# A change to a kernel

A Trainium2 kernel in Tile. Each change is traced through the code before it is run; then its result is given, and at the end why.

## The reference

~~~python
import jax, jax.numpy as jnp
from jax import lax
import numpy as np
D_MODEL = 1024
BATCH = 1
SEQ = 128
DEPTH = 1
DEC_BATCH = 1
DEC_SEQ = 512
PAST_LEN = 128
GRID_W = 64
N_HEADS = 16
N_KV_HEADS = 4
HEAD_DIM = 64
ATT_WIDTH = N_HEADS * HEAD_DIM
KV_WIDTH = N_KV_HEADS * HEAD_DIM
CONV_WIDTH = D_MODEL
CONV_K = 3
D_FF = 2816
Q_BLOCK = 128
ROPE_THETA = 10000.0
AXIS_DIM = HEAD_DIM // 2
N_ADA = 6
EPS = 1e-6
IN_SPLITS = (ATT_WIDTH, KV_WIDTH, KV_WIDTH, CONV_WIDTH, CONV_WIDTH, CONV_WIDTH, D_MODEL, D_MODEL)
IN_WIDTH = 3 * CONV_WIDTH + ATT_WIDTH + 2 * KV_WIDTH + 2 * D_MODEL
kernel_name = "hybrid_diffusion_prefix_gqa_shortconv_step"
def rms_norm(x, g):
    xf = x.astype(jnp.float32)
    y = xf * lax.rsqrt(jnp.mean(xf * xf, axis=-1, keepdims=True) + EPS)
    return (y * g.astype(jnp.float32)).astype(x.dtype)
def dwconv3(x, w):
    xp = jnp.pad(x, ((0, 0), (1, 1), (0, 0)))
    return w[0] * xp[:, :-2] + w[1] * xp[:, 1:-1] + w[2] * xp[:, 2:]
def axial_rope_tables(n):
    rows = n // GRID_W
    row = jnp.repeat(jnp.arange(rows, dtype=jnp.float32), GRID_W)
    col = jnp.tile(jnp.arange(GRID_W, dtype=jnp.float32), rows)
    inv = jnp.power(ROPE_THETA, -jnp.arange(0, AXIS_DIM, 2, dtype=jnp.float32) / AXIS_DIM)
    ang_r = row[:, None] * inv[None, :]
    ang_c = col[:, None] * inv[None, :]
    return (jnp.cos(ang_r), jnp.sin(ang_r), jnp.cos(ang_c), jnp.sin(ang_c))
def _rotate(xh, cos, sin):
    half = xh.shape[-1] // 2
    x1, x2 = xh[..., :half], xh[..., half:]
    c = cos[None, :, None, :]
    s = sin[None, :, None, :]
    return jnp.concatenate([x1 * c - x2 * s, x1 * s + x2 * c], axis=-1)
def apply_axial_rope(x, tabs):
    cr, sr, cc, sc = tabs
    xf = x.astype(jnp.float32)
    out = jnp.concatenate([_rotate(xf[..., :AXIS_DIM], cr, sr), _rotate(xf[..., AXIS_DIM:], cc, sc)], axis=-1)
    return out.astype(x.dtype)
def block_attention(q, k, v):
    B, N, H, D = q.shape
    KV = k.shape[2]
    G = H // KV
    qb_len = Q_BLOCK if N % Q_BLOCK == 0 else N
    nb = N // qb_len
    scale = D ** -0.5
    qb = q.reshape(B, nb, qb_len, KV, G, D).transpose(1, 0, 2, 3, 4, 5)
    def one_block(qblk):
        s = jnp.einsum('bqkgd,btkd->bkgqt', qblk, k).astype(jnp.float32) * scale
        p = jax.nn.softmax(s, axis=-1).astype(v.dtype)
        return jnp.einsum('bkgqt,btkd->bqkgd', p, v)
    o = lax.map(one_block, qb)
    return o.transpose(1, 0, 2, 3, 4, 5).reshape(B, N, H * D)
def mixer(u, p, rope_tabs, ctx_k, ctx_v):
    B, N, _ = u.shape
    z = u @ p["w_in"]
    idx = np.cumsum(np.array(IN_SPLITS))[:-1].tolist()
    q, k, v, b_gate, c_gate, x_in, g_att, g_conv = jnp.split(z, idx, axis=-1)
    q = rms_norm(q.reshape(B, N, N_HEADS, HEAD_DIM), p["q_norm"])
    k = rms_norm(k.reshape(B, N, N_KV_HEADS, HEAD_DIM), p["k_norm"])
    v = v.reshape(B, N, N_KV_HEADS, HEAD_DIM)
    if rope_tabs is None:
        q_used, keys, vals = q, k, v
    else:
        q_used = apply_axial_rope(q, rope_tabs)
        keys = jnp.concatenate([ctx_k.astype(k.dtype), apply_axial_rope(k, rope_tabs)], axis=1)
        vals = jnp.concatenate([ctx_v.astype(v.dtype), v], axis=1)
    att = block_attention(q_used, keys, vals) @ p["w_att_out"]
    conv = (b_gate * dwconv3(c_gate * x_in, p["conv_w"])) @ p["w_conv_out"]
    merged = jax.nn.sigmoid(g_att) * att + jax.nn.sigmoid(g_conv) * conv
    return merged @ p["w_o"], k, v
def conv_ffn(u, p):
    up = dwconv3(u @ p["w_up"], p["conv_ffn"])
    g, val = jnp.split(up, 2, axis=-1)
    return (jax.nn.silu(g) * val) @ p["w_down"]
def trunk_layer(h, ada, p, rope_tabs, ctx_k, ctx_v):
    sh1, sc1, g1, sh2, sc2, g2 = jnp.split(ada, N_ADA, axis=-1)
    u = rms_norm(h, p["g_pre1"]) * (1 + sc1) + sh1
    mo, k, v = mixer(u, p, rope_tabs, ctx_k, ctx_v)
    h = h + g1 * rms_norm(mo, p["g_post1"])
    u = rms_norm(h, p["g_pre2"]) * (1 + sc2) + sh2
    h = h + g2 * rms_norm(conv_ffn(u, p), p["g_post2"])
    return h, k, v
def setup_inputs(seed: int = 0) -> dict:
    key = jax.random.key(seed)
    ks = jax.random.split(key, 24)
    f32 = jnp.float32
    nrm = lambda k, shape, s: (jax.random.normal(k, shape, f32) * s)
    gain = lambda k, shape: 1.0 + 0.05 * jax.random.normal(k, shape, f32)
    return {
        "x_prompt": nrm(ks[0], (BATCH, SEQ, D_MODEL), 1.0),
        "x_sample": nrm(ks[1], (DEC_BATCH, DEC_SEQ, D_MODEL), 1.0),
        "cache_k": nrm(ks[2], (DEC_BATCH, DEPTH, PAST_LEN, N_KV_HEADS, HEAD_DIM), 1.0),
        "cache_v": nrm(ks[3], (DEC_BATCH, DEPTH, PAST_LEN, N_KV_HEADS, HEAD_DIM), 1.0),
        "c": nrm(ks[4], (DEC_BATCH, D_MODEL), 1.0),
        "c_ctx": nrm(ks[5], (D_MODEL,), 1.0),
        "w_ada": nrm(ks[6], (DEPTH, D_MODEL, N_ADA * D_MODEL), 0.5 * D_MODEL ** -0.5),
        "b_ada": nrm(ks[7], (DEPTH, N_ADA * D_MODEL), 0.01),
        "g_pre1": gain(ks[8], (DEPTH, D_MODEL)),
        "g_post1": gain(ks[9], (DEPTH, D_MODEL)),
        "g_pre2": gain(ks[10], (DEPTH, D_MODEL)),
        "g_post2": gain(ks[11], (DEPTH, D_MODEL)),
        "w_in": nrm(ks[12], (DEPTH, D_MODEL, IN_WIDTH), D_MODEL ** -0.5),
        "q_norm": gain(ks[13], (DEPTH, HEAD_DIM)),
        "k_norm": gain(ks[14], (DEPTH, HEAD_DIM)),
        "w_att_out": nrm(ks[15], (DEPTH, ATT_WIDTH, D_MODEL), ATT_WIDTH ** -0.5),
        "conv_w": nrm(ks[16], (DEPTH, CONV_K, CONV_WIDTH), CONV_K ** -0.5),
        "w_conv_out": nrm(ks[17], (DEPTH, CONV_WIDTH, D_MODEL), CONV_WIDTH ** -0.5),
        "w_o": nrm(ks[18], (DEPTH, D_MODEL, D_MODEL), D_MODEL ** -0.5),
        "w_up": nrm(ks[19], (DEPTH, D_MODEL, 2 * D_FF), D_MODEL ** -0.5),
        "conv_ffn": nrm(ks[20], (DEPTH, CONV_K, 2 * D_FF), CONV_K ** -0.5),
        "w_down": nrm(ks[21], (DEPTH, D_FF, D_MODEL), D_FF ** -0.5),
    }
def reference(x_prompt, x_sample, cache_k, cache_v, c, c_ctx, w_ada, b_ada, g_pre1, g_post1, g_pre2, g_post2,
              w_in, q_norm, k_norm, w_att_out, conv_w, w_conv_out, w_o, w_up, conv_ffn, w_down):
    rope_tabs = axial_rope_tables(x_sample.shape[1])
    h_p = x_prompt
    h_s = x_sample
    new_ks = []
    new_vs = []
    for i in range(DEPTH):
        p = {
            "g_pre1": g_pre1[i], "g_post1": g_post1[i], "g_pre2": g_pre2[i], "g_post2": g_post2[i],
            "w_in": w_in[i], "q_norm": q_norm[i], "k_norm": k_norm[i], "w_att_out": w_att_out[i],
            "conv_w": conv_w[i], "w_conv_out": w_conv_out[i], "w_o": w_o[i],
            "w_up": w_up[i], "conv_ffn": conv_ffn[i], "w_down": w_down[i],
        }
        ada_ctx = (jax.nn.silu(c_ctx) @ w_ada[i] + b_ada[i])[None, None, :]
        ada_lat = (jax.nn.silu(c) @ w_ada[i] + b_ada[i])[:, None, :]
        h_p, k_ctx, v_ctx = trunk_layer(h_p, ada_ctx, p, None, None, None)
        new_ks.append(k_ctx)
        new_vs.append(v_ctx)
        h_s, _, _ = trunk_layer(h_s, ada_lat, p, rope_tabs, cache_k[:, i], cache_v[:, i])
    new_k = jnp.stack(new_ks, axis=1)
    new_v = jnp.stack(new_vs, axis=1)
    return (h_p, h_s, new_k, new_v)
_drawn_inputs = setup_inputs
def setup_inputs(seed=0):
    import zlib
    import numpy as np
    out = dict(_drawn_inputs(seed))
    spreads = {}
    factors = {'cache_k': 8.0,
     'cache_v': 8.0,
     'b_ada': 3.529,
     'g_post1': 3.463,
     'g_pre2': 2.903,
     'g_post2': 3.943,
     'q_norm': 8.0}
    for name, (base, spread) in spreads.items():
        noise = np.random.default_rng([zlib.crc32(name.encode()), seed]).standard_normal(out[name].shape)
        drawn = base * np.exp(spread * noise) if base else spread * noise
        out[name] = __import__('jax').numpy.asarray(drawn.astype(out[name].dtype))
    for name, factor in factors.items():
        out[name] = (out[name] * factor).astype(out[name].dtype)
    return out
~~~

## The kernel

This version passes the check below. Parts that the changes do not touch are left out, as marked.

~~~python
import math
import re
from contextlib import ExitStack
import numpy as np
import concourse.bass as bass
import concourse.tile as tile
from concourse import mybir
from concourse.masks import make_identity
from concourse._compat import with_exitstack
F32 = mybir.dt.float32
F32R = mybir.dt.float32r
F16 = mybir.dt.float16
BF16 = mybir.dt.bfloat16
I32 = mybir.dt.int32
AF = mybir.ActivationFunctionType
ALU = mybir.AluOpType
AX = mybir.AxisListType
D = 1024
KT = 8
NCTX = 128
NTOK = 640
# ... lines 22 to 27 left out
HALF = NTOK // 2
NCOL = 644
NACT = NCOL - 2
# ... lines 31 to 37 left out
BLKS = ((0, 320), (320, 640))
# ... lines 39 to 66 left out
647a0 633a1 283a 279a1 266a11 284b 642a0 280a 648a1 643a 653a20 267a 915a 268a0 651a 908a 644a4 269a 649a 608a0 654a 659a 655a
622a 270a 909a 650a0 656a4 259a3 660a 271a 661a1 285a 657a 910b 260a0 286a 665a 623a0 658a3 261a 662a2 272a2 624a 671a21 287a0
625a 663a 288a2 626a 273a2 289a 634a1 919a 677a 290a 664a2 295a0 678a 635a2 672a 679a0 291a 296a 274a 673a 636a 685a10 637a 683a
674a3 638a 297a 691a 680a0 298a 681a 692a 675a 693a1 292a1 299a21 676a5 694a1 703a20 686a 300a 301a1 293a3 302a 666a0 695a 687a
682a1 709a 688a4 697a 294a 652a 710a 303a 704a 696a2 711a0 689a 308a1 667a0 304a 705a 668a 717a01 690a3 669a 715a 712a2 670a
309a 706a3 723a 713a 310a 724a 707a 725a1 311a 718a 714a0 726a0 305a0 735a21 312a12 306a1 727a 719a 307a 708a4 684a0 314a0 741a
720a1 313a 742a 721a 698a 743a0 728a1 736a 744a4 749a01 729a 699a1 315a 745a 722a5 737a 700a 321a1 750a 738a2 322a 755a 316a
# ... lines 74 to 84 stand in the diff
POOL_WAY = "11111111111111111111111101111100"
def rope_tables():
    n, gw, axis = 512, 64, 32
# ... lines 88 to 90 left out
    inv = np.power(np.float32(10000.0), -np.arange(0, axis, 2, dtype=np.float32) / np.float32(axis)).astype(np.float32)
# ... lines 92 to 101 left out
def trunk_layer(ctx, tc, x_prompt, x_sample, cache_k, cache_v, c, c_ctx, w_ada, b_ada, g_pre1, g_post1, g_pre2,
# ... lines 103 to 105 left out
    V, S, G, PE = nc.vector, nc.scalar, nc.gpsimd, nc.tensor
# ... lines 107 to 115 left out
    const = ctx.enter_context(tc.tile_pool(name="const", bufs=1))
    wp = ctx.enter_context(tc.tile_pool(name="wp", bufs=3))
    ra = ctx.enter_context(tc.tile_pool(name="ra", bufs=1))
# ... lines 119 to 125 left out
    def nm(s):
        cnt[0] += 1
        return f"{s}_{cnt[0]}"
    def region(pool, tag, shape, dtype, name):
        return pool.tile([128] + shape, dtype, tag=tag, name=name)
    class Halves:
        def __init__(self, n, dtype, name):
            self.shape, self.dtype, self.name, self.tiles = [4, n], dtype, name, {}
        def half(self, i):
            if i not in self.tiles:
                self.tiles[i] = region(ra, f"r2{'ab'[i]}", self.shape, self.dtype, self.name + "ab"[i])
            return self.tiles[i]
        def at(self, k, n=None):
            x = self.half(k // 4)
            return x[:, k % 4, :] if n is None else x[:, k % 4:k % 4 + n, :]
# ... lines 141 to 150 left out
    state = {"next": 0, "raw": [], "cut": [], "limit": 10}
    def raw_tile():
        return wp.tile([128, 1024], F32, tag="raw", name=nm("raw"), bufs=3)
    class Unit:
        def __init__(self, parts, n):
            self.parts, self.n = parts, n
        def at(self, k, c0=0, cols=None):
            a = k * self.n + c0
            return tuple(x[:, a:a + (self.n if cols is None else cols)] for x in self.parts)
    def split(raw):
        n = raw.shape[1]
        hi = wp.tile([128, 1024], F32R, tag="whi", name=nm("whi"), bufs=3)
        lo = wp.tile([128, 1024], F32R, tag="wlo", name=nm("wlo"), bufs=3)
        S.activation(hi[:, :n], raw, AF.Copy)
        V.tensor_tensor(out=lo[:, :n], in0=raw, in1=hi[:, :n].bitcast(F32), op=ALU.subtract)
        return hi, lo
    halves = []
    def fetch(i):
        while len(state["raw"]) < min(i, len(units), state["limit"]):
            w, k0, nk, c0, n = units[len(state["raw"])]
            if nk * n > 512:
                raw = raw_tile()
            else:
                if not halves:
                    raw = raw_tile()
                    halves.extend([raw[:, 512:1024], raw[:, 0:512]])
                raw = halves.pop()
            nc.sync.dma_start(raw[:, :nk * n].rearrange("p (k c) -> p k c", c=n),
                              w[k0 * 128:(k0 + nk) * 128, c0:c0 + n].rearrange("(k p) c -> p k c", p=128))
            state["raw"].append(raw)
    def cut_upto(m):
        while len(state["cut"]) < min(m, len(units), state["limit"]):
            w, k0, nk, c0, n = units[len(state["cut"])]
            raw = state["raw"][len(state["cut"])]
            state["cut"].append(Unit(split(raw[:, :nk * n]), n))
    def next_unit():
        i = state["next"]
        state["next"] += 1
        fetch(i + 3)
        cut_upto(i + 2)
        return state["cut"][i]
    def mm3(out, ah, al, bh, bl, start, stop):
        PE.matmul(out, ah, bh, start=start, stop=False)
        PE.matmul(out, ah, bl, start=False, stop=False)
        PE.matmul(out, al, bh, start=False, stop=stop)
    def gemm_block(out, unit, xh, xl, blk):
        b0, b1 = BLKS[blk]
# ... lines 198 to 200 left out
    def gemm(xh, xl):
        unit, out = next_unit(), ps2()
        for blk in range(2):
# ... lines 204 to 210 left out
    V.reduce_sum(sel2.rearrange("p (a c) -> p a c", a=2), ident.rearrange("p (a h c) -> p a c h", a=2, h=2)[:, :, 0:2, :], axis=AX.X)
    mhalf = const.tile([128, 8], F32, name="mhalf")
    G.memset(mhalf, -0.5)
    s32 = const.tile([128, 32 * KT + 30], F32, name="s32")
    G.memset(s32, 0.0)
    svec = s32[:, 0:32 * KT].rearrange("p (k c) -> p k c", c=32)
    feat = const.tile([128, 104], F32, name="feat")
# ... lines 218 to 223 stand in the diff
    sht = dp.tile([12, 128], F32, name="sht")
    hd = dp.tile([NT, 128, D], F32, name="hd")
    actd = dp.tile([NJ, 128, NACT], F32, name="actd")
    actl = dp.tile([NJ, 128, NACT], F32, name="actl")
    UH = region(ra, "r0", [KT, NTOK], F32R, "UH")
    UL = region(ra, "r1", [KT, NTOK], F32R, "UL")
# ... lines 230 to 232 left out
        G.tensor_scalar(out=var, in0=ssq, scalar1=inv, scalar2=EPS, op0=ALU.mult, op1=ALU.add)
        G.tensor_tensor(out=r, in0=var, in1=mhalf[:, :n], op=ALU.pow)
# ... lines 235 to 237 left out
    def ada_mm(out, raw, row=0, start=True, stop=True):
# ... lines 239 to 261 left out
        V.tensor_tensor(out=mod[:, 1, :, 0:nf], in0=p[:, 16:16 + 2 * nf].rearrange("p (f r) -> p r f", r=2),
                        in1=feat[:, F_B + 3 * KT:F_B + 3 * KT + nf].unsqueeze(1).broadcast_to((128, 2, nf)), op=ALU.add)
    def gate_load(raw, kind, k, c0=0):
# ... lines 265 to 285 left out
        V.tensor_tensor(out=out, in0=p, in1=vec[:, 0, :], op=ALU.add)
        V.scalar_tensor_tensor(out=out, in0=out, scalar=D ** 0.5, in1=vec[:, 1, :], op0=ALU.mult, op1=ALU.mult)
# ... lines 288 to 292 left out
    gp = gates.enter_context(tc.tile_pool(name="gp", bufs=1, side="right"))
    gate0 = gp.tile([128, NTOK], F32, name="gate0")
# ... lines 295 to 298 left out
    with tc.tile_pool(name="pro", bufs=2) as pro, tc.manual_schedule(engines={mybir.EngineType.SP}):
# ... lines 300 to 482 left out
        whi, wlo = (wp.tile([128, 1024], F32R, tag=x, name=nm(x), bufs=3)[:, 0:512] for x in ("whi", "wlo"))
        raw = state["raw"][0][:, 0:512]
# ... lines 485 to 522 left out
        for f in range(2, KT):
# ... lines 524 to 565 left out
            if f == KT - 2:
# ... lines 567 to 570 left out
                ptr = ps1()
                PE.transpose(ptr[:, 0:32], rows2, ident[0:32, 0:32])
                V.tensor_copy(feat[:, 72:104], ptr[:, 0:32])
# ... lines 574 to 581 stand in the diff
    class Work:
        def __init__(self, name, eng, do, after, rooms):
            self.name, self.ways, self.after, self.rooms, self.done = name, [(eng, do)], [a for a in after if a is not None], rooms, False
            for r in rooms:
                r.left += 1
    def mm3_loose(out, ah, al, bh, bl, start, stop):
# ... lines 588 to 593 stand in the diff
        return works[-1]
    def also(w, eng, do):
        w.ways.append((eng, do))
# ... lines 597 to 619 left out
    with tc.tile_pool(name="att", bufs=1) as at:
        def slots(tag, n, shape, dtype=F32):
# ... lines 622 to 624 left out
        NE, NP_, NT_, NZ, NX, NF, NQ = 2, 5, 6, 3, 3, 3, 4
        ES, PS, PT = slots("E", NE, [NTOK]), slots("P", NP_, [2 * NTOK], F16), slots("PT", NT_, [10, 128], F16)
        ZS, XS, FS, QS = slots("Z", NZ, [260]), slots("X", NX, [256]), slots("QF", NF, [256]), slots("QT", NQ, [2, 2, 128], F32R)
        rq = at.tile([128, NKV * NT, 4], F32, name="rq")
        rk = at.tile([128, NT, 4], F32, name="rk")
        ssqs = at.tile([128, 4, 4], F32, name="ssqs")
        marks = at.tile([128, 8, 12], F32, name="marks")
# ... lines 632 to 639 stand in the diff
        for z in ZS:
            V.memset(z.rearrange("p (h d) -> p h d", h=4)[:, :, HD:HD + 1], EPS)
        VH = VV.rearrange("p s c -> p (s c)").bitcast(F16).rearrange("p (w s c) -> p w s c", w=2, s=6)
        held = {}
        def area(i):
            if i not in held:
                held[i] = ps.tile([128, 1024], F32, tag=f"s2{i}", name=nm("s2"), bufs=1)
# ... lines 647 to 656 left out
        ANY = [(("B", 6),), (("B", 7),)] + AREAS
        def at_bank(room, n=512):
            return bank_of(room.at[0][1])[:, 0:n]
        def area_of(room):
            return area(room.at[0][1] // 2)
        def slot(xs, room):
            return xs[room.at[0][1]]
        def heads(x):
            return x.rearrange("p (h d) -> p h d", d=HD)
        loaded, cut_of, users_of, raw_users = {}, {}, {}, {}
        ring = []
        def load(key, pos):
            after = [w for w in raw_users.get(ring[-3], ())] if len(ring) >= 3 else []
            def do():
                state["limit"] = key[1] + 1
                fetch(key[1] + 1)
            ring.append(key)
            loaded[key] = work(f"load {key}", "SP", do, after)
        def cut(u, pos, early=True):
            made = {}
# ... lines 677 to 686 stand in the diff
            ls = [also(work(f"lo {u}", "DVE", lambda a=a: lo(a, a + 512), [h]), "POOL",
                       lambda a=a: lo(a, a + 512, G)) for a in (0, 512)]
            cut_of[u] = h
            cut_lo[u] = ls
            raw_users["u", u] = ls
        cut_lo = {}
# ... lines 693 to 704 left out
        def turned_rows(name, t, i, src, room, out, orooms, dst, pos, after, double=None):
# ... lines 706 to 718 left out
            sums = work(f"{name} sum", "DVE",
# ... lines 720 to 739 left out
        for t in range(NT):
# ... lines 741 to 758 left out
            c0 = 0 if t == 0 else t * 128
# ... lines 760 to 766 left out
        pv_ = Room(ANY)
        squares, rooms_q = [], []
        for i in range(3):
            vz = Room(any_of("P", NP_))
            rooms_q.append(vz)
            def square(i=i, vz=vz):
                S.activation(slot(PS, vz).bitcast(BF16)[:, 0:512].rearrange("p (s c) -> p s c", s=2), VV[:, 2 * i:2 * i + 2, :], AF.Square)
# ... lines 774 to 785 stand in the diff
            p = at_bank(pu_, 8)
            for g in range(NKV):
                for h in range(2):
# ... lines 789 to 795 stand in the diff
            rooms_v.append(rv)
            def tmp(rv=rv):
                return slot(PS, rv).bitcast(F32)[:, 0:512].rearrange("p (s c) -> p s c", s=2)
# ... lines 799 to 801 left out
            scaled.append(also(work(f"v scale {i}", "POOL", lambda f=vscale: f(G), [vr, sv], [rv]), "DVE",
# ... lines 803 to 820 left out
        def q_tile(g, t):
            n0 = first_step(g, t)
            pos = n0 - 4.0 if n0 >= 4 else -18 + 2 * t if t < 3 else -8.0 + 2 * (t - 3)
            pz = Room(banks(6, 7) if g else ANY)
# ... lines 825 to 862 left out
        outs = {}
        exps_all, schain = [], []
        for n, (g, t, pi) in enumerate(steps):
# ... lines 866 to 969 left out
            if pi in (None, 1):
# ... lines 971 to 973 left out
                xr = Room(any_of("X", NX))
                def spread(pvr=pvr, xr=xr):
                    S.activation(slot(XS, xr), at_bank(pvr)[:, 256:512], AF.Copy)
                def whole(pvr=pvr, u=u, xr=xr):
                    p = at_bank(pvr, 256)
                    V.scalar_tensor_tensor(out=p, in0=p, scalar=u, in1=slot(XS, xr), op0=ALU.mult, op1=ALU.mult)
                def ah(g=g, t=t, src=src):
# ... lines 981 to 987 stand in the diff
                work(f"AL{n}", "DVE", al, [a], [pvr])
        for u in (16, 17, 18):
            load_next(("u", u))
            cut(u, {16: 25, 17: 27, 18: 33}[u])
        load_next(None)
        glast = None
        for blk in range(3):
            pz = Room(banks(6, 7))
            c0, c1 = 256 * blk, min(256 * blk + 256, NTOK)
            for c in range(4):
                def gate(c=c, c0=c0, c1=c1, pz=pz):
# ... lines 999 to 1008 stand in the diff
            for c in range(4):
                def gate(c=c, b0=b0, b1=b1):
                    for k in (2 * c, 2 * c + 1):
                        mm3_loose(area_of(g1)[:, OFF + b0:OFF + b1], *state["cut"][17].at(k), UH[:, k, b0:b1], UL[:, k, b0:b1], k == 0, k == KT - 1)
                glast = work(f"gate1 {blk}.{c}", "PE", gate, cut_lo[17] + [glast] + scored, [g1])
                users_of.setdefault(17, []).append(glast)
# ... lines 1015 to 1022 left out
    rb = ctx.enter_context(tc.tile_pool(name="rb", bufs=1))
    MA = region(rb, "r4", [KT, NTOK], F32, "MA")
    S.activation(MA[:, KT - 2, :], gate0, AF.Sigmoid)
    gates.close()
    sm_ = ctx.enter_context(tc.tile_pool(name="sm", bufs=2))
    S.activation(MA[:, KT - 1, :], gate1[:, OFF:OFF + NTOK], AF.Sigmoid)
    single.close()
    pools = [ctx.enter_context(tc.tile_pool(name="pa", bufs=1, side="right", space=bass.MemoryType.PSUM))]
    def bank(i):
        if i >= 2 and len(pools) == 1:
            early.close()
            pools.append(ctx.enter_context(tc.tile_pool(name="pb", bufs=1, space=bass.MemoryType.PSUM)))
        return pools[i >= 2].tile([128, 512], F32, tag=f"b{i}", name=nm(f"b{i}"))
    cut, raws, pair, TT = {}, {}, {}, {}
    def hi_of(key, raw, to=None):
        n = raw.shape[1]
        if to is None:
            to = tuple(wp.tile([128, 1024], F32R, tag=x, name=nm(x), bufs=3)[:, :n] for x in ("whi", "wlo"))
        cut[key] = (raw, *to)
        S.activation(to[0], raw, AF.Copy)
    def lo_of(key):
        raw, hi, lo = cut[key]
        V.tensor_tensor(out=lo, in0=raw, in1=hi.bitcast(F32), op=ALU.subtract)
    def block(out, key, half, right, start, stop):
        _, hi, lo = cut[key]
        wh, wl = (y[:, half * 512:half * 512 + 512] for y in (hi, lo))
        th, tl = TT[right]
        for k in range(4):
            ws = slice(k * 128, (k + 1) * 128)
            for n, (p, q) in enumerate(((wh, th), (wh, tl), (wl, th))):
                PE.matmul(out, p[:, ws], q[:, k, :], start=start and k == 0 and n == 0, stop=stop and k == 3 and n == 2,
                          skip_group_check=True)
    def temp(tag):
        return sm_.tile([128, HALF], F32, tag=tag, name=nm(tag), bufs=1)
# ... lines 1057 to 1060 left out
        V.tensor_tensor(out=dst, in0=pair[j][b], in1=pair.pop((j, tag)), op=ALU.add)
    def minus(out, a, b):
        V.tensor_tensor(out=out, in0=a, in1=b, op=ALU.subtract)
    def minus_both(out, a, b):
        V.scalar_tensor_tensor(out=out, in0=a, scalar=-1.0, in1=b, op0=ALU.mult, op1=ALU.subtract)
    RIGHT = {"A11": "B11", "A12": "B21", "S2": "T2", "S1": "T1", "S3": "T3", "S4": "B22", "A22": "T4"}
    PLACE = {"A11": (0, 0), "A12": (0, 1), "S1": (1, 0), "S2": (1, 1), "S3": (2, 0), "S4": (2, 1), "A22": (3, 0)}
    HT = NTOK // 2
    WA = rb.tile([128, 4 * NTOK], F32, tag="r7a", name="WA")
    WB = rb.tile([128, 3328], F32, tag="r7b", name="WB")
    MS = WB[:, 2 * NTOK:2 * NTOK + 2048]
    ROWS = [WA[:, i * NTOK:(i + 1) * NTOK] for i in range(4)] + [WB[:, i * NTOK:(i + 1) * NTOK] for i in range(4)]
    for i in range(2):
        for h in range(2):
            TT[f"wB{i + 1}{h + 1}"] = tuple(x[:, 4 * i:4 * i + 4, h * HT:(h + 1) * HT] for x in (UH, UL))
    SHARED = {"r5a": ("T1", "T2"), "r5b": ("T3", "T4"), "r6a": ("B11", "B21"), "r6b": ("B22",)}
    fp16s = {}
# ... lines 1078 to 1091 stand in the diff
    def whole(out, name):
        hi, lo = TT["w" + name]
        V.tensor_tensor(out=out, in0=hi.bitcast(F32), in1=lo.bitcast(F32), op=ALU.add)
    def right_of(name, x):
        tag = next(t for t, names in SHARED.items() if name in names)
# ... lines 1097 to 1100 left out
        hi, lo = TT["m" + name] = (z[:, 0], z[:, 1])
        S.activation(hi, x, AF.Copy, scale=C1)
        V.scalar_tensor_tensor(out=lo, in0=x, scalar=C1, in1=hi, op0=ALU.mult, op1=ALU.subtract)
    making = [
        [lambda: whole(Xa, "B11"), lambda: whole(Xb, "B12")], [lambda: whole(Xc, "B22"), lambda: whole(Xd, "B21")],
        [lambda: right_of("B11", Xa), lambda: minus(Xa, Xa, Xb), lambda: right_of("T1", Xa)],
# ... lines 1107 to 1116 stand in the diff
        return outs
    PAIRS = [("GA", i) for i in range(1, 4)] + [(x, i) for i in range(4) for x in "CXB"] + [("GC", i) for i in range(4)]
    NP = len(PAIRS)
    AT = {"GA": O_GA, "C": O_C, "X": O_X, "B": O_B, "GC": O_GC}
    ROWS_OF = {"C": 0, "X": 1, "B": 2}
# ... lines 1122 to 1132 left out
        raw = raws[key] = raw_tile()
# ... lines 1134 to 1158 left out
        G.tensor_scalar(out=unscale(m), in0=dscale(m), scalar1=C1, scalar2=None, op0=ALU.mult)
        G.tensor_tensor(out=unscale(m), in0=unscale(m), in1=MINUS, op=ALU.pow)
# ... lines 1161 to 1164 left out
    def msums(m):
        a1, a2 = raws["m", m, 0], raws["m", m, 1]
# ... lines 1167 to 1177 left out
            parts16[m, part // 2] = [wp.tile([128, 2, 1024], F16, tag=x, name=nm(x), bufs=3) for x in ("whi", "wlo")]
        to = tuple(x[:, part % 2, :n] for x in parts16[m, part // 2])
        cut["m", m, part] = (src, *to)
        S.activation(to[0], src, AF.Copy, scale=dscale(m))
    def mlo(m, part):
        raw, hi, lo = cut["m", m, part]
        V.scalar_tensor_tensor(out=lo, in0=raw, scalar=dscale(m), in1=hi, op0=ALU.mult, op1=ALU.subtract)
# ... lines 1185 to 1190 left out
        full = [bank((3 * m + i) % 8) for i in range(3)]
# ... lines 1192 to 1251 left out
    def times(out, a, b, sign=1.0):
        if isinstance(sign, float) and sign == 1.0:
            V.tensor_tensor(out=out, in0=a, in1=b, op=ALU.mult)
        else:
            V.scalar_tensor_tensor(out=out, in0=a, scalar=sign, in1=b, op0=ALU.mult, op1=ALU.mult)
    acc = WB[:, 3200:3328]
    lent_ada = rb.tile([128, 2, 1024], F32, tag="r6b", name="ada")
# ... lines 1259 to 1265 stand in the diff
        if j == 0:
            for i, x in enumerate((scsh[:, :, 0:2], scsh[:, :, 2:4])):
                S.activation(scal[:, 72 + 16 * 0:88].rearrange("p (k c) -> p k c", c=2), x, AF.Square, scale=(8.0 * 2 ** 2.5, 2 ** 0.5)[i],
                             accum_out=(SSQ, C1INV)[i])
        elif j == 1:
            p = bank(4)
            total_of(p, [SSQ, C1INV])
            scale_of(C1, p)
        elif j == 4:
            for m in range(3):
                mload(m)
        elif j == 6:
            msquare(0)
        elif j == 7:
# ... lines 1280 to 1285 left out
            mlo(0, 0)
            adds[1]()
# ... lines 1288 to 1299 stand in the diff
            shift_fold(acc, bank((2 * j + 4) % 8))
    BH = Halves(NTOK, F32R, "BH")
    BL = region(ra, "r3", [KT, NTOK], F32R, "BL")
# ... lines 1303 to 1310 left out
        S.activation(x, x, AF.Sigmoid, scale=unscale(m, sign))
# ... lines 1312 to 1337 left out
        V.tensor_tensor(out=mod[:, 1, :, 2:8], in0=p[:, 0:12].rearrange("p (r f) -> p r f", r=2),
                        in1=feat[:, b:b + 6].unsqueeze(1).broadcast_to((128, 2, 6)), op=ALU.add)
    turned_shift = []
    gate_load(xraw, 3, 0, 256)
    for m, (x, i) in enumerate(PAIRS):
# ... lines 1343 to 1345 left out
        before = PAIRS[m - 1] if m else (None, None)
        if before[0] in ("GA", "GC"):
# ... lines 1348 to 1376 left out
        for slot in (2, 4, 5):
            if (m, slot) in SHIFTS:
                also(slot, shift_add, SHIFTS[m, slot])
        if m == NP - 1:
            also(3, lambda: turned_shift.append(shift_rows()))
        mix(m, ex)
    MH = [region(rb, f"r5{x}", [4, NTOK], F32R, f"MH{x}") for x in "ab"]
    ML = [region(rb, f"r6{x}", [4, NTOK], F32R, f"ML{x}") for x in "ab"]
    units += [(w_o, 2 * q, 2, 0, 512) for q in range(4)]
    mix_last(NP - 1)
    sigma(ROWS[6], NP - 1)
    sigma(ROWS[7], NP - 1, -1)
    S.activation(scal[:, 88:89], mhalf[:, 0:1], AF.Silu)
    GA0, GA1 = (region(ra, f"r{i}", [5, D], F32, f"GA{i}") for i in range(2))
    gaccs, gvec = [[GA0[:, i, :]] for i in range(2)], GA0[:, 4, :].rearrange("p (i c) -> p i c", i=2)
    graws = [GA1[:, k % 2, :] for k in range(KT)]
    saccs, sraws = [[GA0[:, 2 + i, :]] for i in range(2)], [GA1[:, 2 + k % 3, :] for k in range(KT)]
    def scale_load(k):
# ... lines 1395 to 1406 left out
    for j in range(KT):
# ... lines 1408 to 1423 left out
        _, hi, lo = cut["v", j]
        outs = plain_gemm(j + 2, hi, lo, BH, BL)
# ... lines 1426 to 1428 left out
        for h, (out, (b0, b1)) in enumerate(zip(outs, BLKS)):
# ... lines 1430 to 1432 left out
        V.tensor_tensor(out=sg, in0=sg, in1=MA[:, j, :], op=ALU.add)
# ... lines 1434 to 1466 left out
        V.tensor_tensor(out=TT[name][1][:, :, a:b], in0=QUAD[src][:, :, a:b], in1=TT[name][0][:, :, a:b], op=ALU.subtract)
# ... lines 1468 to 1483 left out
        V.tensor_scalar(out=neg, in0=neg, scalar1=-1.0, scalar2=None, op0=ALU.mult)
# ... lines 1485 to 1488 left out
        G.tensor_scalar(out=ssq[t][:, 0:1], in0=ssq[t][:, 0:1], scalar1=D * EPS, scalar2=None, op0=ALU.add)
    def scaled(t, i):
        cs = slice(i * 512, (i + 1) * 512)
        V.tensor_tensor(out=TX[:, 2 + t % 2, cs], in0=(PA, PB)[i][t], in1=WR[:, 1 if t == 0 else 0, cs], op=ALU.mult)
# ... lines 1493 to 1498 left out
        G.tensor_tensor(out=r, in0=r, in1=mhalf[:, 0:1], op=ALU.pow)
# ... lines 1500 to 1504 left out
        V.scalar_tensor_tensor(out=h, in0=TX[:, 2 + t % 2, :], scalar=roots[t], in1=h, op0=ALU.mult, op1=ALU.add)
# ... lines 1506 to 1510 left out
        V.tensor_scalar(out=TX[:, t % 2, :], in0=WR[:, 2 + t % 3, :], scalar1=roots[t], scalar2=None, op0=ALU.mult)
# ... lines 1512 to 1537 left out
    C2, SSQ2 = scal2[:, 56:57], scal2[:, 59:60]
# ... lines 1539 to 1548 left out
    def up_hi(key, raw, d, to=None):
        n = raw.shape[1]
        if to is None:
            to = tuple(wp.tile([128, 2, 1024], F16, tag=x, name=nm(x), bufs=3)[:, 0, :n] for x in ("whi", "wlo"))
        cut[key] = (raw, *to, d)
        S.activation(to[0], raw, AF.Copy, scale=d)
    def up_lo(key):
        raw, hi, lo, d = cut[key]
        V.scalar_tensor_tensor(out=lo, in0=raw, scalar=d, in1=hi, op0=ALU.mult, op1=ALU.subtract)
        cut[key] = (raw, hi, lo)
    def up_square(raw, out):
        S.activation(spare["T1"].bitcast(BF16)[:, 0:raw.shape[1]], raw, AF.Square, accum_out=out)
    def pair_square(j):
        up_square(raws[j].rearrange("p i c -> p (i c)"), SSQ2)
    def pair_scaled(j, p):
        scale_of(up_scale(j), p)
        u = up_unscale(j)
        G.tensor_scalar(out=u, in0=up_scale(j), scalar1=C2, scalar2=None, op0=ALU.mult)
        G.tensor_tensor(out=u, in0=u, in1=MIN2[:, 0:1], op=ALU.pow)
        w = cffn.rearrange("p (d i j) -> p d i j", d=3, i=2)[:, :, :, j]
        G.tensor_scalar(out=w, in0=w, scalar1=u, scalar2=None, op0=ALU.mult)
# ... lines 1570 to 1577 left out
        G.tensor_scalar(out=u, in0=d, scalar1=C2, scalar2=None, op0=ALU.mult)
        G.tensor_tensor(out=u, in0=u, in1=MIN2, op=ALU.pow)
        G.tensor_tensor(out=u[:, 1:2], in0=u[:, 1:2], in1=MIN2[:, 0:1], op=ALU.mult)
# ... lines 1581 to 1598 left out
    def plain(j, tok, i, step):
        if step == 0:
            plain_out[j, tok, i] = bank(PLAIN_BANKS[j, tok, i])[:, 0:HALF]
        block(plain_out[j, tok, i], (j, i), step, f"B{step + 1}{tok + 1}", step == 0, step == 1)
# ... lines 1603 to 1609 left out
        a21, a11, a12 = r[:, 0:512], r[:, 1024:1536], r[:, 1536:2048]
# ... lines 1611 to 1642 left out
        V.tensor_tensor(out=ys[0], in0=ys[0], in1=ys[1], op=ALU.mult)
# ... lines 1644 to 1646 left out
        ys, parts = acts(j)
        S.activation(parts[0], ys[0], AF.Copy)
    def act_lo(j):
        ys, parts = acts(j)
        V.tensor_tensor(out=parts[1], in0=ys[0], in1=parts[0].bitcast(F32), op=ALU.subtract)
# ... lines 1652 to 1958 left out
    plain(1, 0, 1, 0)
    plain_copy(0, 0, 0)
    plain_copy(0, 0, 1)
    adds[1]()
    plain(1, 0, 1, 1)
    plain_copy(1, 0, 0)
    pair_square(2)
    adds[2]()
    plain(0, 1, 0, 0)
    plain_copy(1, 0, 1)
    adds[3]()
    plain(0, 1, 0, 1)
    plain_copy(0, 1, 0)
    right_hi("T2", "22")
    p = bank(0)
    total_of(p, [SSQ2])
    pair_scaled(2, p)
    right_lo("T2", "22")
    plain(0, 1, 1, 0)
    adds = sums(2)
    adds[0]()
    adds[1]()
    plain(0, 1, 1, 1)
    plain_copy(0, 1, 1)
    right_hi("T1", "11")
    right_lo("T1", "11")
    up_hi((2, 0), left(2, 0), up_scale(2))
    plain(1, 1, 0, 0)
    up_lo((2, 0))
    up_hi((2, 1), left(2, 1), up_scale(2))
    plain(1, 1, 0, 1)
    plain_copy(1, 1, 0)
    up_lo((2, 1))
# ... lines 1992 to 1994 left out
    plain(1, 1, 1, 0)
# ... lines 1996 to 2009 left out
    AL, AH = [A0[:, i, :] for i in range(3)], [A0[:, 3, :], A1[:, 0, :], A1[:, 1, :]]
# ... lines 2011 to 2259 left out
def kernel(**inputs):
# ... lines 2261 to 2270 left out
    for name, a in arrays.items():
        args.append(nc.dram_tensor(name, a.shape, _mybir.dt.from_np(a.dtype), kind="ExternalInput").ap())
    for i, (shape, dtype) in enumerate(_OUTS):
        dt = _mybir.dt.from_np(_np.dtype(dtype))
        args.append(nc.dram_tensor(f"out_{i}_dram", shape, dt, kind="ExternalOutput").ap())
# ... lines 2276 to 2279 left out
~~~

## The check

Each version is built for the chip and then run in the instruction-level simulator with its race detector on. The run must end, and the outputs must be finite and agree with the reference within bounds. A version can fail by a data race, a semaphore race, a deadlock, NaN or inf, wrong values, a read of memory that it has not written, or a refusal by the build. The simulator fills memory that was never written with NaN and refuses most reads of bytes that still belong to an earlier tile. Tile gives a tile its slot at its first write; tiles of one tag take their slots in the order in which the code first writes them, while other ready work may be reordered; a deadlock over slots is found when the kernel is built.

## Change 1, to the kernel above

~~~diff
--- before.py
+++ after.py
@@ -74,11 +74,11 @@
 751a 746a2 323a 739a 752a3 317a 324a 756a 747a 701a 753a 757a1 767a2 740a3 702a 327a2 716a0 758a0 768a 759a 328a 769a 325a00
 779a01 754a0 761a 329a 326b 318a1 780a 730a 319a0 760a4 771a1 330a 320a 781a 772a 334a1 785a 782a4 331a4 335a 773a1 332a2 786a
 770a 783a 787a 336a 333a 912a 337a 791a 784a5 793a02 340a1 914a 788a2 338a22 913b 916a 799a 762a1 339a 731a1 800a 732a 801a0
-917b 748a 789a 733a 341a 802a3 790a0 918b 811a21 734a 794a 763a0 342a 920a0 764a 795a 817a 921a 803a 765a 796a0 818a 812a 922a
+  748a 789a 733a 341a 802a3 790a0   811a21 734a 794a 763a0 342a 920a0 764a 795a 817a 921a 803a 765a 796a0 818a 812a 922a
 819a1 797a 923a 343a 804a4 813a 766a 825a10 805a 924a 823a 814a1 798a2 774a1 820a4 831a 821a 344a0 832a 815a 833a0 826a 816a3
 345a3 843a20 834a2 346a 827a 835a 792a0 822a1 849a 775a2 828a3 850a 776a 806a 851a1 836a0 829a 777a 844a 857a01 807a1 852a0 778a
 808a 830a5 845a 925a1 853a 863a 809a 926a 846a1 864a 810a 858a 865a0 927a 854a2 837a 855a 928a 859a 847a 930a0 860a4 869a 848a4
-875a12 929a 861a 866a2 824a1 867a 881a 882a 876a 838a 883a 862a1 877a 931a 868a3 878a3 887a 932a 839a0 879a 884a0 933a 889a01
+875a12 929a 917a 918a 861a 866a2 824a1 867a 881a 882a 876a 838a 883a 862a1 877a 931a 868a3 878a3 887a 932a 839a0 879a 884a0 933a 889a01
 880a0 885a 934a 840a 856a0 841a 895a 886a5 896a 842a 935a2 897a 890a 898a1 936a 891a 899a 937a 892a4 901a 900a2 938a 943a 893a
 939a 894a4 940a 870a 888a1 871a2 872a 902a 873a 874a 941a 903a1 904a 942a 905a 906a
 """
@@ -218,6 +218,20 @@
     F_B, F_PRE1, F_PRE2, F_CONV = 16, 64, 72, 80
     scsh = const.tile([128, KT, 4], F32, name="scsh")
     mod = const.tile([128, 2, 2, KT], F32, name="mod")
+    ones16 = const.tile([128, 128], BF16, name="ones16")
+    G.memset(ones16, 1.0)
+    attc = const.tile([128, 8], F32, name="attc")
+    AD, AU = [[attc[:, 2 * a + j % 2:2 * a + j % 2 + 1] for j in range(KT)] for a in range(2)]
+    ASSQ, AG, AGS, AMINUS = (attc[:, 4 + i:5 + i] for i in range(4))
+    G.memset(AMINUS, -1.0)
+    MAGIC = float(0x5f3759df + (14 << 23))
+    def total_of(p, sums, c=400):
+        for i, a in enumerate(sums):
+            PE.matmul(p[:, c:c + 1], ones16, a.bitcast(BF16)[:, 1:2], start=i == 0, stop=i == len(sums) - 1, skip_group_check=True)
+    def root_bits(out, x):
+        V.tensor_scalar(out=out.bitcast(I32), in0=x.bitcast(I32), scalar1=-0.5, scalar2=MAGIC, op0=ALU.mult, op1=ALU.add)
+    def scale_of(out, p, c=400):
+        root_bits(out, p[:, c:c + out.shape[1]])
     ones = const.tile([128, 32], F32, name="ones")
     G.memset(ones, 1.0)
     bct = dp.tile([32, 128], F32, name="bct")
@@ -574,8 +588,8 @@
                 V.tensor_scalar(out=feat[:, F_PRE2:F_PRE2 + KT], in0=feat[:, F_PRE2:F_PRE2 + KT], scalar1=D ** 0.5, scalar2=None,
                                 op0=ALU.mult)
         state["next"] = KT
-    AH = Halves(NTOK, F32R, "AH")
-    AL = region(ra, "r3", [KT, NTOK], F32R, "AL")
+    AH = Halves(NTOK, F16, "AH")
+    AL = region(ra, "r3", [KT, NTOK], F16, "AL")
     class Room:
         def __init__(self, places, at=None):
             self.places, self.at, self.left = places, at, 0
@@ -588,6 +602,23 @@
         for n, (a, b) in enumerate(((ah, bh), (ah, bl), (al, bh))):
             PE.matmul(out, a, b, start=start and n == 0, stop=stop and n == 2, skip_group_check=True)
     SHIFT = 15
+    UA = 18
+    att_parts = {}
+    def att_square(j, raw):
+        parts = [wp.tile([128, 2, 1024], F16, tag=x, name=nm(x), bufs=3) for x in ("whi", "wlo")]
+        att_parts[j] = (raw, parts[0][:, 0, :], parts[1][:, 0, :])
+        state["cut"].append(Unit(att_parts[j][1:], 128))
+        S.activation(parts[0][:, 1, :].bitcast(BF16), raw, AF.Square, accum_out=ASSQ)
+    def att_scale(j, p):
+        scale_of(AD[j], p)
+        G.tensor_scalar(out=AU[j], in0=AD[j], scalar1=AG, scalar2=None, op0=ALU.mult)
+        G.tensor_tensor(out=AU[j], in0=AU[j], in1=AMINUS, op=ALU.pow)
+    def att_hi(j):
+        raw, hi, lo = att_parts[j]
+        S.activation(hi, raw, AF.Copy, scale=AD[j])
+    def att_lo(j):
+        raw, hi, lo = att_parts[j]
+        V.scalar_tensor_tensor(out=lo, in0=raw, scalar=AD[j], in1=hi, op0=ALU.mult, op1=ALU.subtract)
     works = []
     def work(name, eng, do, after=(), rooms=()):
         works.append(Work(name, eng, do, list(after), list(rooms)))
@@ -632,8 +663,6 @@
         vrow = at.tile([128, 256], F32, name="vrow")
         vcol = at.tile([128, 8], F32, name="vcol")
         backs = at.tile([128, 2], F32, name="backs")
-        some = at.tile([128, 128], BF16, name="some")
-        G.memset(some, 1.0)
         for i in range(2):
             G.tensor_scalar(out=backs[:, i:i + 1], in0=ident[:, 0:1], scalar1=2.0 ** (SHIFT * i), scalar2=None, op0=ALU.mult)
         warm = at.tile([128, 1], F32, name="warm")
@@ -677,10 +706,17 @@
             old = users_of.get(u - 3, [])
             def hi():
                 raw = state["raw"][u]
+                if u == UA:
+                    att_square(0, raw)
+                    return
                 made["x"] = (raw,) + tuple(wp.tile([128, 1024], F32R, tag=x, name=nm(x), bufs=3) for x in ("whi", "wlo"))
                 S.activation(made["x"][1], raw, AF.Copy)
                 state["cut"].append(Unit(made["x"][1:], units[u][4]))
             def lo(a, b, eng=V):
+                if u == UA:
+                    if a == 0:
+                        att_lo(0)
+                    return
                 raw, h, l = made["x"]
                 eng.tensor_tensor(out=l[:, a:b], in0=raw[:, a:b], in1=h[:, a:b].bitcast(F32), op=ALU.subtract)
             h = work(f"hi {u}", "ACT", hi, [loaded["u", u], cut_of.get(u - 1)] + old)
@@ -774,12 +810,14 @@
             squares.append(work(f"v square {i}", "ACT", square, [v_copies[t] for t in ((1,), (2, 3), (4, 0))[i]], [vz]))
         def v_total():
             for i in range(6):
-                PE.matmul(at_bank(pv_, 256), some, slot(PS, rooms_q[i // 2]).bitcast(BF16)[:, i % 2 * 256:i % 2 * 256 + 256], start=i == 0,
+                PE.matmul(at_bank(pv_, 256), ones16, slot(PS, rooms_q[i // 2]).bitcast(BF16)[:, i % 2 * 256:i % 2 * 256 + 256], start=i == 0,
                           stop=i == 5, skip_group_check=True)
         vt = work("v total", "PE", v_total, squares, rooms_q + [pv_])
         def v_row():
             V.tensor_scalar(out=vrow.bitcast(I32), in0=at_bank(pv_, 256).bitcast(I32), scalar1=-0.5, scalar2=float(0x5f3759df + (14 << 23)),
                             op0=ALU.mult, op1=ALU.add)
+            V.reduce_sum(AGS, at_bank(pv_, 256), axis=AX.X)
+            root_bits(AG, AGS)
         vr = work("v row", "DVE", v_row, [vt], [pv_])
         pu_ = Room(ANY)
         def v_back():
@@ -789,7 +827,10 @@
                     PE.matmul(p[64 * h:64 * h + 64, 2 * g:2 * g + 2], vrow[:, g * HD:(g + 1) * HD], (ident if h else backs)[:, 0:2],
                               start=True, stop=True, tile_position=(0, 64 * h), skip_group_check=True)
         vb = work("v back", "PE", v_back, [vr], [pu_])
-        vu = work("v un", "DVE", lambda: V.reciprocal(vcol, at_bank(pu_, 8)), [vb], [pu_])
+        def v_un():
+            V.reciprocal(vcol, at_bank(pu_, 8))
+            V.tensor_scalar(out=vcol, in0=vcol, scalar1=AG, scalar2=None, op0=ALU.mult)
+        vu = work("v un", "DVE", v_un, [vb], [pu_])
         scaled, rooms_v = [], []
         for i in range(3):
             rv = Room(any_of("P", NP_))
@@ -981,7 +1022,7 @@
                     S.activation(AH.at(2 * g, 2)[:, :, t * 128:(t + 1) * 128], src(), AF.Copy)
                 def al(g=g, t=t, src=src):
                     V.tensor_tensor(out=AL[:, 2 * g:2 * g + 2, t * 128:(t + 1) * 128], in0=src(),
-                                    in1=AH.at(2 * g, 2)[:, :, t * 128:(t + 1) * 128].bitcast(F32), op=ALU.subtract)
+                                    in1=AH.at(2 * g, 2)[:, :, t * 128:(t + 1) * 128], op=ALU.subtract)
                 r = work(f"R{n}", "ACT", spread, list(pvs), [pvr, xr])
                 o = work(f"O{n}", "DVE", whole, [r], [pvr, xr])
                 a = work(f"AH{n}", "ACT", ah, [o], [pvr])
@@ -999,10 +1040,20 @@
                     p = at_bank(pz, c1 - c0)
                     for k in (2 * c, 2 * c + 1):
                         mm3_loose(p, *state["cut"][16].at(k), UH[:, k, c0:c1], UL[:, k, c0:c1], k == 0, k == KT - 1)
+                    if (c0, c) == (0, 1):
+                        total_of(at_bank(pz), [ASSQ])
                 glast = work(f"gate0 {blk}.{c}", "PE", gate, cut_lo[16] + [glast], [pz])
                 users_of.setdefault(16, []).append(glast)
-            work(f"gate0 out {blk}", "ACT", lambda c0=c0, c1=c1, pz=pz: S.activation(gate0[:, c0:c1], at_bank(pz, c1 - c0), AF.Copy),
-                 [glast], [pz])
+            def gate_out(blk=blk, c0=c0, c1=c1, pz=pz):
+                S.activation(gate0[:, c0:c1], at_bank(pz, c1 - c0), AF.Copy)
+                if blk == 0:
+                    att_scale(0, at_bank(pz))
+                elif blk == 1:
+                    att_hi(0)
+            outw = work(f"gate0 out {blk}", "ACT", gate_out, [glast] + ([cut_of[UA]] if blk == 0 else []), [pz])
+            if blk == 1:
+                for x in cut_lo[UA]:
+                    x.after.append(outw)
         g1 = Room(AREAS)
         scored = [w for w in works if w.name == f"s{len(steps) - 1}"]
         for blk, (b0, b1) in enumerate(BLKS):
@@ -1078,14 +1129,6 @@
     scal = sm_.tile([128, 4 * 24], F32, name="scal", bufs=1)
     C1, C1INV, SSQ, MINUS = (scal[:, 90 + i:91 + i] for i in range(4))
     G.memset(MINUS, -1.0)
-    ones16 = sm_.tile([128, 128], BF16, name="ones16", bufs=1)
-    G.memset(ones16, 1.0)
-    MAGIC = float(0x5f3759df + (14 << 23))
-    def total_of(p, sums, c=400):
-        for i, a in enumerate(sums):
-            PE.matmul(p[:, c:c + 1], ones16, a.bitcast(BF16)[:, 1:2], start=i == 0, stop=i == len(sums) - 1, skip_group_check=True)
-    def scale_of(out, p, c=400):
-        V.tensor_scalar(out=out.bitcast(I32), in0=p[:, c:c + out.shape[1]].bitcast(I32), scalar1=-0.5, scalar2=MAGIC, op0=ALU.mult, op1=ALU.add)
     def quad(x, i):
         return x[:, i * 4 * HT:(i + 1) * 4 * HT].rearrange("p (k c) -> p k c", k=4)
     Xa, Xb, Xc, Xd = quad(WA, 0), quad(WA, 1), quad(WB, 0), quad(WB, 1)
@@ -1107,10 +1150,18 @@
         [lambda: right_of("B21", Xd), lambda: minus(Xb, Xc, Xb), lambda: right_of("T3", Xb)],
         [lambda: right_of("B22", Xc), lambda: minus_both(Xc, Xa, Xc), lambda: right_of("T2", Xc)],
         [lambda: minus_both(Xd, Xc, Xd), lambda: right_of("T4", Xd)]]
-    def plain_gemm(n, hi, lo, xh, xl):
+    def att_next(j, p):
+        total_of(p, [ASSQ])
+        att_scale(j, p)
+        att_hi(j)
+        att_lo(j)
+    def plain_gemm(n, hi, lo, xh, xl, between=None):
         outs = []
         for h, (b0, b1) in enumerate(BLKS):
-            outs.append(bank((2 * n + h) % 8)[:, 0:HT])
+            if h and between:
+                between(full)
+            full = bank((2 * n + h) % 8)
+            outs.append(full[:, 0:HT])
             for k in range(KT):
                 ws = slice(k * 128, (k + 1) * 128)
                 mm3(outs[h], hi[:, ws], lo[:, ws], xh.at(k)[:, b0:b1], xl[:, k, b0:b1], k == 0, k == KT - 1)
@@ -1259,7 +1310,11 @@
     for i in range(2):
         ada2_load(KT + i, lent_ada[:, i])
     for j in range(KT):
-        unit = next_unit()
+        unit = state["cut"][state["next"]]
+        state["next"] += 1
+        fetch(state["next"] + 2)
+        if j + 1 < KT:
+            att_square(j + 1, state["raw"][state["next"]])
         if j < 6:
             for f in making[j]:
                 f()
@@ -1288,12 +1343,12 @@
             mhi(0, 1)
             adds[2]()
             msquare(1)
-        outs = plain_gemm(j, *unit.parts, AH, AL)
+        outs = plain_gemm(j, *unit.parts, AH, AL, (lambda p: att_next(j + 1, p)) if j + 1 < KT else None)
         for out, (b0, b1) in zip(outs, BLKS):
             if j < 2:
-                times(MA[:, j, b0:b1], out, MA[:, KT - 2 + j, b0:b1])
+                times(MA[:, j, b0:b1], out, MA[:, KT - 2 + j, b0:b1], AU[j])
             else:
-                S.activation(MA[:, j, b0:b1], out, AF.Copy)
+                S.activation(MA[:, j, b0:b1], out, AF.Copy, scale=AU[j])
         if j == 1:
             V.tensor_copy(acc, ada2_mm((KT, KT + 1), bank((2 * j + 4) % 8)))
         elif j == 2:
~~~

### Trace

1. Hunks in order.
 - Schedule string: `917b` and `918b` are dropped from their place and `917a 918a` appear after `929a`.
 - Constants: `ones16`, `attc` (AD, AU, ASSQ, AG, AGS, AMINUS), `total_of`, `root_bits` and `scale_of` move up or are new.
 - `AH` (tags r2a, r2b) and `AL` (tag r3) become F16.
 - `UA = 18` with `att_square`, `att_scale`, `att_hi`, `att_lo` (tags whi, wlo).
 - `some` goes and `ones16` replaces it.
 - `cut`: unit 18 takes the new path.
 - v: `AGS` and `AG` are made, and `vcol` is multiplied by `AG`.
 - `al` loses a bitcast.
 - gate0: a `total_of` goes into the gate's bank, and the out works gain the scale and hi parts.
 - The duplicate helpers are removed.
 - `plain_gemm` gains `between`.
 - The att projection loop uses `att_square` and `AU`.

2. Schedule. Do the numbers still name the same works? No `work(...)` call is added or removed. From 16 on, each unit is load, hi, lo, lo. With `908a 909a 910b` as hi and two lo works of unit 16, hi 17 is 912, its lo works are 913 and 914, load 18 is 915, hi 18 is 916, and lo 18 is 917 and 918. With 919 the load of None, gate0 block 0 is 920 to 923 and its out is 924; block 1 is 925 to 928 and its out is 929. The lo works of 18 now follow 929, which `x.after.append(outw)` demands at blk 1. `916a` stands before 924, which `[cut_of[UA]]` demands. The numbering is consistent.

3. Constants. `G.memset(ones16, 1.0)` and `G.memset(AMINUS, -1.0)` write SBUF on GpSimd, which is legal. AD takes columns 0 and 1, AU columns 2 and 3, and ASSQ, AG, AGS, AMINUS columns 4 to 7, so all eight are distinct. AG and AGS are written in `v_row` by VectorE, before `v_un` reads AG through v back and vr. `att_scale` reads AG on GpSimd, from SBUF; Tile orders that by access.

4. Magnitudes. MAGIC gives about 2^14/sqrt(x). The v sum of squares is roughly 128·256·64 + 640·256, about 2.3e6, so AG is about 11; attention values of a few tens become hundreds, well inside F16. The weight part has a sum of about 128, AD about 1450, and scaled weights about 45. `AU = (AD*AG)^-1` undoes both, and `vcol` carries AG once. The arithmetic closes.

5. `AH`/`AL` in F16. The smaller tiles share tags with later F32R tiles, and a slot is sized to the largest. `al` reads PSUM fp32 minus F16 and writes F16 to SBUF, with one PSUM input on VectorE: legal. All four matmul inputs of the att projection are F16. Closed.

6. Unit 18 path. `hi` calls `att_square(0, raw)`, which appends `cut[18]` after 16 and 17, since each hi follows `cut_of.get(u - 1)`. The square goes to `parts[0][:, 1, :]` and hi to `parts[0][:, 0, :]`, which are disjoint. The [128,2,1024] F16 tile is 4096 bytes per partition, equal to the old F32R one. `att_lo(0)` reads the hi that 929 wrote. The second lo work does nothing, harmlessly.

7. gate0. The lines are `if (c0, c) == (0, 1): total_of(at_bank(pz), [ASSQ])` after the k loop of c = 1. The group for block 0 is one accumulation over columns 0 to 255 of bank `pz`:
 - c = 0: k = 0, 1, with `k == 0` giving start = True on the first matmul.
 - c = 1: k = 2, 3, start False. Then `total_of` writes column 400 with `start=i == 0`, that is start = True, because the list has one element.
 - c = 2: k = 4, 5, start False. c = 3: k = 6, 7, stop at 7.
 Does column 400 protect columns 0 to 255? The Trainium skill's PSUM page says that a first matmul clears the written bits of the whole 2 KiB bank on every quadrant its output touches, not only of the columns written. `ones16` has 128 columns, so the output covers all four quadrants. Bits of columns 0 to 255 are therefore clear after c = 1.

8. Following that: the first matmul of k = 4 has start False, finds clear bits and overwrites columns 0 to 255. The partial sum of k = 0 to 3 is lost, and later terms add onto k = 4 only. PE issues in program order, and each gate work waits on the previous one through `[glast]`, so c = 2 always comes after `total_of`. `mm3_loose` and `total_of` both pass `skip_group_check=True`, so the group check does not stop it.

9. Size of the error. `gate_out` copies the damaged block into `gate0[:, 0:256]`; `S.activation(MA[:, KT - 2, :], gate0, AF.Sigmoid)` makes the gate, and `times(MA[:, j, b0:b1], out, MA[:, KT - 2 + j, b0:b1], AU[j])` at j = 0 uses it. Half of a 1024-long dot product of about unit size is missing for 128 features and 256 tokens. The gate is off by a tenth or more in one eighth of the features, which `w_o` spreads over every output feature of these tokens, h_p among them. All values stay finite. Column 400 itself is right, so AD and AU are sound.

10. `plain_gemm`. `between(full)` runs at h = 1, after the h = 0 group has reached k = 7, and before `full` is rebound. Its start = True clears bits in a bank whose group is finished; the data stay and are only read. Columns 0 to 319 and 400 are disjoint. The same trick is safe here, unlike in step 7.

11. Projection loop. At j = 0, `state["cut"][18]` exists if next is 18, and `att_square(1, raw[19])` appends index 19 for j = 1; at j = 6 unit 25 is made, and j = 7 passes None. AU alternates by j % 2, so AU[j + 1] written during gemm j does not touch AU[j]. `times` with an AP sign falls to `scalar_tensor_tensor`. In code order the whi and wlo tags hold at most two att pairs of their three slots here. Where `state["limit"]` and `state["next"]` are reset is left out; nothing printed contradicts it.

12. Weighing. The only fault found is in gate0 block 0: the one-column total in the middle of an open accumulation group. It is certain on every schedule, raises no error, and gives finite but wrong gates. The forecast is a run that ends and disagrees with the reference.

Verdict before the run: it gives wrong values (chance of passing: 6 in 100).

### Result

The version gave wrong values.

~~~text
output 0 (1, 128, 1024): relative error 5.117e-02 (under 2e-2 is asked for); farthest at (0, 105, 763): -0.12081003189086914 for 0.8030304908752441
output 1 (1, 512, 1024): relative error 4.228e-02 (under 2e-2 is asked for); farthest at (0, 109, 170): -2.562278985977173 for -4.1597900390625
output 2 (1, 1, 128, 4, 64): relative error 5.188e-07 (under 2e-2 is asked for); farthest at (0, 0, 11, 2, 38): -0.042796000838279724 for -0.04279923439025879
output 3 (1, 1, 128, 4, 64): relative error 5.485e-07 (under 2e-2 is asked for); farthest at (0, 0, 64, 0, 10): 2.963125705718994 for 2.9631295204162598
~~~

## Why change 1 failed

Another version passed the same check. Against the failing version (the hunks that bear on the fault; 10 others are left out):

~~~diff
--- before.py
+++ after.py
@@ -1040,17 +1047,18 @@
                     p = at_bank(pz, c1 - c0)
                     for k in (2 * c, 2 * c + 1):
                         mm3_loose(p, *state["cut"][16].at(k), UH[:, k, c0:c1], UL[:, k, c0:c1], k == 0, k == KT - 1)
-                    if (c0, c) == (0, 1):
+                    if c == 3 and c0 != 256:
                         total_of(at_bank(pz), [ASSQ])
                 glast = work(f"gate0 {blk}.{c}", "PE", gate, cut_lo[16] + [glast], [pz])
                 users_of.setdefault(16, []).append(glast)
             def gate_out(blk=blk, c0=c0, c1=c1, pz=pz):
                 S.activation(gate0[:, c0:c1], at_bank(pz, c1 - c0), AF.Copy)
-                if blk == 0:
-                    att_scale(0, at_bank(pz))
-                elif blk == 1:
+                if blk != 1:
+                    att_scale(blk // 2, at_bank(pz))
+                else:
                     att_hi(0)
-            outw = work(f"gate0 out {blk}", "ACT", gate_out, [glast] + ([cut_of[UA]] if blk == 0 else []), [pz])
+                    att_square(1, state["raw"][UA + 1])
+            outw = work(f"gate0 out {blk}", "ACT", gate_out, [glast] + ([cut_of[UA]] if blk == 0 else [loaded["u", UA + 1]]), [pz])
             if blk == 1:
                 for x in cut_lo[UA]:
                     x.after.append(outw)
~~~

The lines are `if (c0, c) == (0, 1):` and `total_of(at_bank(pz), [ASSQ])`. Block 0 of gate0 is one accumulation over k = 0 to 7 in columns 0 to 255 of bank `pz`, with start only at k = 0. After k = 3, `total_of` writes column 400 of the same bank with `start=i == 0`, which is True for a list of one.

The deciding rule comes from the Trainium skill's PSUM page: a first matmul clears the written bits of the whole 2 KiB bank on every quadrant it writes, and `ones16` spans all four. The first product of k = 4 then overwrites, so k = 0 to 3 are lost. The sigmoid of that gate multiplies attention feature tile 0 for tokens 0 to 255, and `w_o` spreads the error. The farthest points fit: prompt token 105, and sample token 109, which is 237 in the joint order if the prompt's 128 come first. Outputs 2 and 3, taken before the gate, agree with the reference.

The repair's `if c == 3 and c0 != 256:` places the total after k = 7, when the group is finished. That cures the fault. The other changes shown shift the scale one tile ahead.

A chip would be harmed: the page says such a clear gives wrong numbers and no error (not run).

The trace in hindsight. Steps 7 and 8 decided it: the total in mid-group with start True, and the loss of k = 0 to 3. Recounted and holding: works 916 to 918 and 924 to 929, the v sum near 2.3e6 giving AG near 11, AD near 1450, 4096 bytes per weight tile, and unit 25 at j = 6.

Step 11 rested on left-out resets of `state["next"]` and `state["limit"]`. Outputs that are finite and only a few percent off fit its reading and step 4's scaling. The separate use of the same total in `plain_gemm` (step 10), after a finished group, shows no sign of harm. No second fault was named.

To carry over. When a change slips a start-flagged matmul into a PSUM bank that another work fills over several calls, check that the other group has not begun or has reached its last matmul; disjoint columns do not protect it on the same quadrants.
